# A change to a kernel

A Trainium2 kernel in raw Bass. Each change is traced through the code before it is run; then its result is given, and at the end why.

## The inputs

From the reference program:

~~~python
D_MODEL = 1024
BATCH = 1
SEQ = 256
DEPTH = 2
CTX_LEN = 256
GRID_W = 64
N_MOD = 9
D_FF = 2816
NORM_EPS = 1e-6
RWKV_HEAD = 64
D_RWKV = 3 * D_MODEL // 4
RWKV_HEADS = D_RWKV // RWKV_HEAD
DECAY_RANK = 64
ICLR_RANK = 64
GATE_RANK = 128
DECAY_SCALE = 0.606531
GN_EPS = 64e-5
D_FOURIER = D_MODEL // 4
FOURIER_GROUPS = 4
FOURIER_GROUP = D_FOURIER // FOURIER_GROUPS
D_A_IN = 3 * D_RWKV + DECAY_RANK + ICLR_RANK + GATE_RANK
D_EVEN_IN = D_A_IN + D_FOURIER
D_MIX_EVEN = D_RWKV + D_FOURIER
D_CONV = 3 * D_MODEL // 4
CONV_WIDTH = 31
POOL_WIDTHS = (2, 4, 8, 16)
D_POOL = D_MODEL // 4
POOL_GROUP = D_POOL // len(POOL_WIDTHS)
D_ODD_IN = 2 * D_CONV + D_POOL
D_MIX_ODD = D_CONV + D_POOL
HEAD_DIM = 64
ATTN_GROUPS = ((128, 1), (512, 4), (2048, 16))
N_GROUPS = len(ATTN_GROUPS)
HEADS_PER_GROUP = 6
N_ATTN_HEADS = N_GROUPS * HEADS_PER_GROUP
ATTN_WIDTH = N_ATTN_HEADS * HEAD_DIM
ATTN_OUT_WIDTH = HEADS_PER_GROUP * HEAD_DIM
NUM_BUCKETS = 32
MAX_DISTANCE = 2048
def setup_inputs(seed=0):
    out = dict(first_inputs(seed))
    for name, value in second_inputs(seed + 1).items():
        if name != "x":
            out[name + "_2"] = value
    return out
def setup_inputs(seed=0):
    import zlib
    import numpy as np
    out = dict(_drawn_inputs(seed))
    spreads = {}
    factors = {'ctx': 3.959,
     'c_ctx': 5.756,
     'e_k_k': 7.526,
     'e_gn_w': 7.342,
     'e_gn_b': 28.0,
     'o_conv_b': 8.0,
     'o_cnorm_g': 6.131,
     'o_pool_scale': 4.365,
     'rel_bias_2': 8.0,
     'b_in_2': 8.0}
    for name, (base, spread) in spreads.items():
        noise = np.random.default_rng([zlib.crc32(name.encode()), seed]).standard_normal(out[name].shape)
        drawn = base * np.exp(spread * noise) if base else spread * noise
        out[name] = __import__('jax').numpy.asarray(drawn.astype(out[name].dtype))
    for name, factor in factors.items():
        out[name] = (out[name] * factor).astype(out[name].dtype)
    return out
~~~

## The kernel

This version passes the check below. Parts that the changes do not touch are left out, as marked.

~~~python
from contextlib import ExitStack, contextmanager
import numpy as np
import concourse.bass as bass
from concourse import mybir
F32 = mybir.dt.float32
ALU = mybir.AluOpType
ACT = mybir.ActivationFunctionType
AX_X = mybir.AxisListType.X
P = 128
D = 1024
KD = D // P
SEQ = 256
DFF = 2816
KF = DFF // P
RW = 768
KR = RW // P
NMOD = 9
DS = 0.606531
GN_EPS = 64e-5
CONVW = 31
POOLW = (2, 4, 8, 16)
LAT = SEQ // P
BOTH_TILES = range(6, 19)
HEADS = 6
GROUPS = ((128, 1), (512, 4), (2048, 16))
RET_H = 4
ALPHA = 4 ** 0.25
NEG = -1.0e30
RING = 4
SLOT = 2048
DOWN_SLOT = 11 * P
STREAM = []
ADA_TILES = 72
ADA_PAIRS = 2 * ADA_TILES // 2
ADA_RING = 4
ADA_FIRST = 8
ADA_SHIFT = ADA_FIRST // 2
ADA_ORDER = tuple(range(KD, 2 * KD)) + tuple(range(KD)) + tuple(range(2 * KD, 2 * ADA_TILES))
ADA_DOWN = 6
def _ffn(name, gate_up, up, down, l):
    return [(name + "_gu", 22, 1, "quarters", gate_up, l, up), (name + "_down", 16, 2, "down", down, l, 0)]
def _seven(name, gate_up, up, down, l):
    return [(name + "_gu", 22, 1, "quarters", gate_up, l, up), (name + "_down", 12, 3, "quarters_down", down, l, 0)]
SEVEN = ("f2_0", "f1_1", "f2_1", "fx_0", "fx_1")
STREAM += _ffn("f1_0", "ffn1_w_gu", DFF, "ffn1_w_down", 0)
STREAM += [("e_in", 11, 1, "cols", "e_w_in", 0, 0), ("e_out", 4, 1, "cols", "e_w_out", 0, 0)]
STREAM += _seven("f2_0", "ffn2_w_gu", DFF, "ffn2_w_down", 0) + _seven("f1_1", "ffn1_w_gu", DFF, "ffn1_w_down", 1)
STREAM += [("o_in", 6, 1, "pair", "o_w_in", 0, RW), ("o_q", 1, 1, "cols", "o_w_in", 0, 2 * RW),
           ("o_out", 4, 1, "cols", "o_w_out", 0, 0)]
STREAM += _seven("f2_1", "ffn2_w_gu", DFF, "ffn2_w_down", 1)
for _l in range(2):
    STREAM += [(f"qk_a{_l}", 9, 1, "quarters_cols", "w_in_2", _l, 0), (f"v_a{_l}", 5, 1, "quarters_cols", "w_in_2", _l, 2304),
               (f"qk_r{_l}", 8, 1, "quarters_cols", "w_in_2", _l, 3456), (f"v_r{_l}", 8, 1, "cols", "w_in_2", _l, 5504),
               (f"g_r{_l}", 8, 1, "quarters_cols", "w_in_2", _l, 7552), (f"gate{_l}", 8, 1, "quarters_cols", "w_in_2", _l, 9600),
               (f"ap{_l}", 4, 1, "flat", "w_attn_proj_2", _l, 0), (f"rp{_l}", 8, 1, "tall", "w_ret_proj_2", _l, 0),
               (f"out{_l}", 4, 1, "cols", "w_out_2", _l, 0)]
    STREAM += _seven(f"fx_{_l}", "w_ffn_gate_2", "w_ffn_up_2", "w_ffn_down_2", _l)
WEIGHTS = ("ffn1_w_gu", "ffn1_w_down", "ffn2_w_gu", "ffn2_w_down", "e_w_in", "e_w_out", "o_w_in", "o_w_out",
           "w_in_2", "w_attn_proj_2", "w_ret_proj_2", "w_out_2", "w_ffn_gate_2", "w_ffn_up_2", "w_ffn_down_2")
SLOT_USED = {"cols": SLOT, "pair": SLOT, "down": DOWN_SLOT, "tall": SLOT, "flat": 3 * 256, "quarters": SLOT, "quarters_cols": SLOT,
             "quarters_down": SLOT}
class Stage:
    pass
def place_stages():
    table, slot, group = {}, 0, 0
    for name, slots, per_group, cut, matrix, layer, col in STREAM:
        st = Stage()
        st.slots, st.per_group, st.cut, st.matrix, st.layer, st.col = slots, per_group, cut, matrix, layer, col
        st.first, st.group = slot, group
        table[name] = st
        slot, group = slot + slots, group + slots // per_group
    return table
ST = place_stages()
VEC = {}
_at = 0
for _name, _n in [("ada_b", 2 * 144), ("norm_g", 2 * 48), ("final_g", KD), ("mu", 20), ("w0", 12),
                  ("a0", 12), ("k_k", 6), ("k_a", 6), ("r_k", 6), ("gn_w", 6), ("gn_b", 6), ("conv_w", 6 * CONVW),
                  ("conv_b", 6), ("cnorm_g", 6), ("pool_scale", 2), ("b_in", 2 * 66), ("ln", 2 * 4 * KD),
                  ("eps6", 1), ("eps5", 1), ("gneps", 1), ("cond", 2 * KD)]:
    VEC[_name] = (_at, _n)
    _at += _n
NVEC = _at
class Steps:
    def __init__(self, known):
        self.known, self.found, self.count, self.open = known, {}, {}, {}
        self.sems = {}
    def step(self, name):
        engine = name.split(".")[0]
        assert name not in self.found, name
        self.count[engine] = self.count.get(engine, 0) + 1
        self.found[name] = [self.count[engine], 0]
        if engine in self.open:
            self.open[engine].append(name)
        return self.sems[engine], 1
    def past(self, name, i=0):
        if self.known is None:
            return self.sems[name.split(".")[0]], 1
        at, per = self.known[name]
        return self.sems[name.split(".")[0]], (at + per * i if per else at)
    @contextmanager
    def loop(self, eng, engine, turns):
        start = self.count.get(engine, 0)
        self.open[engine] = []
        with eng.Fori(0, turns) as i:
            yield i
        per = self.count.get(engine, 0) - start
        for name in self.open.pop(engine):
            self.found[name][1] = per
        self.count[engine] = start + per * turns
class Slot:
    def __init__(self, st, i, j):
        self.i = i
        self.l = RING * i + j
        self.n = st.first + j + RING * i
        self.pos = (st.first + j) % RING
        self.turn = (st.first + j) // RING + i
        g = j // st.per_group
        self.group = st.group + g + (RING // st.per_group) * i
        self.par = (st.group + g) % 2
        self.opens = j % st.per_group == 0
        self.closes = j % st.per_group == st.per_group - 1
        self.half = j % st.per_group
        self.item = g + (RING // st.per_group) * i
def program(nc, A, known):
    S = Steps(known)
    step, past = S.step, S.past
    with ExitStack() as ctx:
        def sb(name, *shape):
            return ctx.enter_context(nc.sbuf_tensor(name, [P, *shape], F32))
        def sem(name):
            return ctx.enter_context(nc.semaphore(name))
        ring = sb("ring", RING, SLOT)
        h = sb("h", 2, KD, SEQ)
        y = sb("y", 2, KD, SEQ)
# ... lines 135 to 147 left out
        ps = ctx.enter_context(nc.psum_tensor("ps", [P, 8, 512], F32))
# ... lines 149 to 159 left out
        def V(name, k=0, n=1):
            at = VEC[name][0]
            if isinstance(k, int):
                return vec[:, at + k:at + k + n]
            return vec[:, bass.ds(k + at, n)]
        for e in ("pe", "dve", "act", "pool"):
            S.sems[e] = sem(f"{e}_step")
        cond_in = sem("cond_in")
        ada_landed = [sem(f"ada{k}_landed") for k in range(ADA_RING)]
        shift_landed = [sem(f"shift{k}_landed") for k in range(ADA_SHIFT)]
        wide_summed = sem("wide_weights_summed")
        landed = [sem(f"slot{k}_landed") for k in range(RING)]
# ... lines 172 to 215 left out
        def hidden_tile(l):
            return l // 2 + 11 * (l % 2)
        def pairs_of(s, name):
            return (4, 0) if name.endswith("_gu") else (min(4, 11 - 4 * s.half), 4 * s.half)
        def quarter(s, i, n=4):
            return ring[:, s.pos, 512 * i:512 * i + n * P]
        def summed_at(s, name):
            return 34 * SEVEN.index(name.rsplit("_", 1)[0]) + (22 if name.endswith("_down") else 0) + s.l + 1
        BEFORE = {"n1": "f1_0_down", "n2": "e_out", "n3": "f2_0_down", "n4": "f1_1_down", "n5": "o_out", "n6": "f2_1_down"}
        def updated(name, g):
            return ST[name].group + g + 3
        def squares_of(name):
            return (y[:, 0:2], 1) if name == "n1" else (squares.unsqueeze(1), 2)
        PROJECTIONS = {"qk_a": (0, 0), "v_a": (9, None), "qk_r": (14, 18), "g_r": (22, 34), "gate": (30, 50)}
        def stage_of(name):
            return name[:-1], int(name[-1])
        def projected_at(s, name):
            base, l = stage_of(name)
            return 38 * l + PROJECTIONS[base][0] + s.l + 1
        def bias_at(s, name):
            base, l = stage_of(name)
            return 66 * l + PROJECTIONS[base][1] + 2 * s.l
        def projection_sums(s, name):
            return (late_sums if name[0] == "g" else early_sums)[:, s.n % 2]
        def projection_quads(s, name):
            return (late_quads if name[0] == "g" else early_quads)[:, s.n % 2]
        def quarters_bank(s):
            return ps[:, 2 * s.par:2 * s.par + 2, :].rearrange("p a b -> p (a b)").rearrange("p (a t) -> p a t", t=P)
        def seven_slots(name):
            return [(s, name + part) for part in ("_gu", "_down") for s in slots_flat(name + part)]
        def released(name):
            return ST[name].group + 2
# ... lines 248 to 304 left out
        CONV_PE = 2
        CONV_DVE = KR - CONV_PE
# ... lines 307 to 315 left out
        quads = take(2, 8, P)
        ada_shifts = arena[:, 0:ADA_SHIFT * 2 * D].rearrange("p (n c d) -> p n c d", n=ADA_SHIFT, c=2)
        cursor[0] = KF * 512
        wide_in_sums = take(4, 4, SEQ)
        wide_sums = take(2, 4, 512)
        wide_quads = take(2, 8, SEQ)
        ada_ring = take(ADA_RING, 2, D)
        cond = take(2, D)
        ada_products = take(2, D)
        cursor[0] = 0
        qk_a = take(18, SEQ)
        v_a = take(2, 1280)
        qk_r = take(16, SEQ)
        v_r = take(2, 2048)
        g_r = take(16, SEQ)
        gates = take(16, SEQ)
        brow = take(1280 + 2048)
        strip = take(18, SEQ)
        scratch_at = cursor[0]
        sc_sb = take(2, 3 * SEQ)
        pt_sb = take(6, P)
        a_m, a_nm, a_l, a_rl = take(2), take(2), take(2), take(2)
        rot_a, rot_b = take(2, SEQ), take(2, SEQ)
        cursor[0] = scratch_at
        st_sb = take(2, SEQ)
        o_sb = take(4, SEQ)
        o_sq = take(4, SEQ)
        o_rs = take(SEQ)
        cursor[0] = 15360
        early_sums, early_quads, row_steps = take(2, 4, 512), take(2, 4, P), take(5, P)
        cursor[0] = 0
        late_sums, late_quads = take(2, 4, 512), take(2, 4, P)
        h_sums = y[:, 0].rearrange("p k t -> p (k t)").rearrange("p (i j t) -> p i j t", i=4, j=4)
        y_a = h[:, 1, 0:6, :].rearrange("p a b -> p (a b)")[:, 0:3 * SEQ].rearrange("p (a b) -> p a b", a=3)
        rope = h[:, 1, 6:8, :]
        decay = y[:, 1].rearrange("p (h m) t -> p h m t", m=2)
        def tile_of(s, m, n=SEQ):
            return ps[:, s.par, m * SEQ:(m + 1) * SEQ] if n == SEQ else ps[:, 2 * s.par + m, 0:n]
        def tiles_of(s):
            return ps[:, s.par, :].rearrange("p (m t) -> p m t", m=2)
        def seg2(bank, n=1):
            return ps[:, bank, :].rearrange("p (s t) -> p s t", s=2)
        shift_rows = sg[:].rearrange("p a b -> p (a b)")
        dist_bias = pt_sb.rearrange("p a b -> p (a b)")[:, 0:512]
        strips = bass.AP(A["scratch"].tensor, 255, [[511, P], [P * 512, 18], [1, SEQ]])
        UNITS = 2 * KR
        LEVELS = 6
        ORDER = ((2, 3, 0, 1), (3, 2, 1, 0))
        FIRST, SECOND = slice(0, 64), slice(64, P)
        def unit(u):
            return 0 <= u < UNITS
        def sides(u):
            return (FIRST, SECOND) if u % 2 == 0 else (SECOND, FIRST)
        def readout_of(p):
            t = KR - 1 if p == UNITS + 1 else (p - 4) // 2 if p % 2 == 0 else -1
            return t if 0 <= t < KR else None
        QT = [(hd, qt) for hd in range(HEADS) for qt in range(2)]
        HALVES = 32
        def attention_at(i):
            due = lambda n: n // 2 if n % 2 == 0 and 0 <= n < 2 * len(QT) else None
            return due(i), due(i - 3), due(i - 5)
        def retention_at(i):
            return [(i - at) // 6 if (i - at) % 6 == 0 and 0 <= (i - at) // 6 < RET_H else None for at in (1, 3, 4, 5, 6, 7)]
        CONV_BANKS = (2, 3)
        CONV_ORDER = (0, 1, 4, 5, 2, 3)
        def landed_by(name, s):
            return 16 * (s.turn + 1)
        def ada_turn(pair):
            return (pair if pair < ADA_SHIFT else pair - ADA_SHIFT) // ADA_RING
        def wide_bank(s):
            return ps[:, 4 * s.par:4 * s.par + 4, :].rearrange("p a b -> p (a b)").rearrange("p (a t) -> p a t", t=SEQ)
        def ada_sum_of(n):
            return n + min(n + 1, 5 * KD)
        block = ctx.enter_context(nc.Block())
        @block.sync
        def _(sp):
            sp.dma_start(h[:], A["x"]).then_inc(x_in, 16)
            for name, *_rest in STREAM:
                used = SLOT_USED[ST[name].cut]
                for s in slots(sp, "sp", name, peel=(name == "f1_0_gu")):
                    if name == "f1_0_gu" and isinstance(s.n, int) and 0 < s.n < RING:
                        sp.wait_ge(shift_landed[ADA_SHIFT - 1], 16)
                    if not (isinstance(s.n, int) and s.n < RING):
                        sp.wait_ge(slots_used, s.n - (RING - 1))
                    sp.dma_start(ring[:, s.pos, 0:used],
                                 A[f"w_{name}"][bass.ds(s.l, 1)].rearrange("a p c -> p (a c)")).then_inc(landed[s.pos], 16)
            for k in range(0, KD, 2):
                sp.wait_ge(*past(f"act.final{k + 1}"))
                sp.dma_start(A["out"][:, k:k + 2], h[:, 0, k:k + 2]).then_inc(out_done, 16)
            sp.wait_ge(out_done, 16 * KD // 2)
        @block.gpsimd
        def _(pool):
            pool.dma_start(cond.rearrange("p a b -> p (a b)"), A["cond"].to_broadcast([P, 2 * D])).then_inc(cond_in, 16)
            pool.dma_start(vec[:], A["vec"]).then_inc(vec_in, 16)
            for n in range(ADA_RING):
                pool.dma_start(ada_ring[:, n], A["ada_t"][n]).then_inc(ada_landed[n], 16)
            for n in range(ADA_SHIFT):
                pool.dma_start(ada_shifts[:, n], A["ada_t"][ADA_SHIFT + n]).then_inc(shift_landed[n], 16)
            for n in range(2 * ADA_SHIFT, ADA_PAIRS):
                last_of = n - ADA_RING if n - ADA_RING >= 2 * ADA_SHIFT else n - ADA_RING - ADA_SHIFT
                pool.wait_ge(*past(f"dve.ada_sum{ada_sum_of(2 * last_of + 1)}"))
                pool.dma_start(ada_ring[:, n % ADA_RING], A["ada_t"][n]).then_inc(ada_landed[n % ADA_RING], 16)
            pool.wait_ge(psum_free, released("e_in"))
            pool.dma_start(masks, A["masks"]).then_inc(even_in, 16)
            pool.dma_start(dft, A["dft"]).then_inc(even_in, 16)
            nc.gpsimd.memset(shift_pad, 0.0).then_inc(*step("pool.pad_zero"))
            pool.dma_start(ups, A["ups"][0]).then_inc(ups_in, 16)
            pool.wait_ge(psum_free, released("e_out"))
            nc.gpsimd.memset(t_inv, 0.0).then_inc(*step("pool.t_zero"))
            pool.wait_ge(even_in, 32)
            def level_of(u, lev):
                mask = level_mask[:, u % 2, lev].unsqueeze(1).to_broadcast([P, 8, 64])
                nc.gpsimd.tensor_tensor(am[:, lev % 2].rearrange("p h c t -> p (h c) t"),
                                        n_own[:, u % 2].rearrange("p h c t -> p (h c) t"), mask,
                                        ALU.mult).then_inc(*step(f"pool.am{u}_{lev}"))
            for p in range(-1, UNITS):
                if unit(p):
                    for lev in range(2, LEVELS):
                        pool.wait_ge(*past(f"pe.x{p}_{lev - 2}"))
                        if lev == 2:
                            pool.wait_ge(*past(f"dve.tt{p}_0"))
                        level_of(p, lev)
                if unit(p + 1):
                    if (p + 1) % 2 == 0 and p > 0:
                        pool.wait_ge(*past(f"pe.up{(p + 1) // 2}"))
                        pool.dma_start(ups, A["ups"][(p + 1) // 2 + 1]).then_inc(ups_in, 16)
                    elif p == -1:
                        pool.wait_ge(*past("pe.up0"))
                        pool.dma_start(ups, A["ups"][1]).then_inc(ups_in, 16)
                    if unit(p):
                        pool.wait_ge(*past(f"pe.x{p}_{LEVELS - 2}"))
                    pool.wait_ge(*past(f"act.n_own{p + 1}"))
                    level_of(p + 1, 0)
                    if unit(p):
                        pool.wait_ge(*past(f"pe.x{p}_{LEVELS - 1}"))
                    level_of(p + 1, 1)
            pool.wait_ge(ups_in, 16 * (KR + 1))
            taps_made = [0]
            def two_taps():
                i = 2 * taps_made[0]
                if i < CONV_PE * CONVW:
                    at = VEC["conv_w"][0] + CONV_DVE * CONVW + i
                    nc.gpsimd.tensor_tensor(taps[:, i:i + 2], ident[:].unsqueeze(1).to_broadcast([P, 2, P]),
                                            vec[:, at:at + 2].unsqueeze(2).to_broadcast([P, 2, P]), ALU.mult) \
                        .then_inc(*step(f"pool.tap{taps_made[0]}"))
                    taps_made[0] += 1
            def weight_sums(name, normed, part=("_gu", "_down")):
                for s, stage in seven_slots(name):
                    if not stage.endswith(part):
                        continue
                    if stage.endswith("_gu") and s.l == 2:
                        pool.wait_ge(*past(f"dve.{normed}_y{KD - 1}"))
                    if name in ("f2_0", "f1_1") and s.l > 3:
                        two_taps()
                    n = pairs_of(s, stage)[0]
                    both, less, rest = (w_sums[:, s.pos, i, 0:n * P] for i in (0, 1, 3))
                    pool.wait_ge(landed[s.pos], landed_by(stage, s))
                    nc.gpsimd.tensor_tensor(both, quarter(s, 2, n), quarter(s, 3, n), ALU.add) \
                        .then_inc(*step(f"pool.both_{s.key}"))
                    pool.wait_ge(*past(f"pool.both_{s.key}"))
                    nc.gpsimd.tensor_tensor(less, both, quarter(s, 0, n), ALU.subtract) \
                        .then_inc(*step(f"pool.less_{s.key}"))
                    pool.wait_ge(*past(f"pool.less_{s.key}"))
                    nc.gpsimd.tensor_tensor(rest, quarter(s, 1, n), less, ALU.subtract).then_inc(pool_summed, 1)
            pool.wait_ge(*past(f"dve.mixed{KR - 1}"))
            weight_sums("f2_0", "n2")
            weight_sums("f1_1", "n3")
            pool.wait_ge(psum_free, released("o_in"))
            pool.dma_start(pool_params, A["pool_params"]).then_inc(pool_in, 16)
            weight_sums("f2_1", "n5", ("_gu",))
            pool.wait_ge(psum_free, released("f2_1_gu"))
            pool.dma_start(rope, A["rope"]).then_inc(two_in, 16)
            pool.dma_start(decay, A["decay"]).then_inc(two_in, 16)
            pool.dma_start(sc_sb[0:32, 0, 0:512], A["onehot"]).then_inc(two_in, 16)
            pool.dma_start(sc_sb[0:32, 0, 512:530], A["rel_bias"]).then_inc(two_in, 16)
            pool.dma_start(sc_sb[0:18, 1, 0:512], A["distmask"]).then_inc(two_in, 16)
            weight_sums("f2_1", "n5", ("_down",))
            for l in range(2):
                if l:
                    pool.wait_ge(psum_free, released("g_r0"))
                pool.dma_start(brow, A["brow"][l:l + 1, :].to_broadcast([P, 3328])).then_inc(brow_in, 16)
                pool.wait_ge(psum_free, released(f"out{l}"))
                weight_sums(f"fx_{l}", f"ln{l}0")
        @block.tensor
        def _(pe):
            mm = nc.tensor.matmul
            def linear(name, x, n, kts=KD, tiles=2, ready=None, behind=None, half_ready=None):
                st = ST[name]
                for s in (slots_flat(name) if ready or behind else slots(pe, "pe", name)):
                    pe.wait_ge(landed[s.pos], landed_by(name, s))
                    if half_ready and s.l < 2:
                        pe.wait_ge(*past(half_ready(s.l)))
                    if s.opens:
                        pe.wait_ge(psum_free, s.group + 1)
                    for m in range(tiles):
                        for k in range(kts):
                            if ready and s.l == 0 and m == 0:
                                pe.wait_ge(*past(ready(k)))
                            w = ring[:, s.pos, (k * tiles + m) * P:(k * tiles + m + 1) * P]
                            if n == SEQ:
                                out, rhs_ = tile_of(s, m), x(k + kts * s.half)
                            else:
                                out, rhs_ = seg2(2 * s.par + m), x(k + kts * s.half)
# ... lines 519 to 531 left out
            def sum_tiles(name, parts, out, ready):
                for k, part in enumerate(parts):
                    if ready(k):
                        pe.wait_ge(*past(ready(k)))
                    last = mm(out, ones[:], part, start=(k == 0), stop=(k == len(parts) - 1))
                last.then_inc(*step(f"pe.{name}"))
            def idle_products(n):
                for _ in range(n):
                    mm(ps[:, 7, 0:P], ones[:], blk[:], start=True, stop=True)
# ... lines 541 to 550 left out
                def behind(g):
                    if g:
                        group(g - 1)
                    if g == groups - 1:
                        group(g)
# ... lines 556 to 563 left out
                def behind(g):
                    if g:
                        group(g - 1)
                    if g == 3:
                        group(g)
# ... lines 569 to 576 left out
            REGION = {1: 0, 2: 1, 6: 2, 7: 3, 4: 4, 5: 5, 3: 6}
# ... lines 578 to 692 left out
            def at(hd, c):
                return slice((4 * hd + c) * 64, (4 * hd + c) * 64 + 64)
# ... lines 695 to 738 left out
            def part(lo, hi=None):
                return ps[:, 2, lo:lo + P if hi is None else hi]
# ... lines 741 to 796 left out
            def chunk_step(u, n):
                if unit(u):
                    (chunk_rhs, chunk_u, chunk_y)[n % 3](u, n // 3)
# ... lines 800 to 807 left out
            def key_norm(t):
                pe.wait_ge(*past(f"act.kk_sq{t}"))
                pe.wait_ge(*past(f"act.sig{t}"))
                mm(ps[:, 3, :], blk[:], kk, start=True, stop=True).then_inc(*step(f"pe.kk_sum{t}"))
            def values_tok(t):
                pe.wait_ge(*past(f"act.sig{t}"))
                for c in range(4):
                    last = nc.tensor.transpose(ps[:, 4, c * P:(c + 1) * P], z_a[:, 12 + t, c * P:(c + 1) * P], ident[:])
                last.then_inc(*step(f"pe.v_tok{t}"))
# ... lines 817 to 887 left out
            def readout_mean(t):
                pe.wait_ge(*past(f"act.y_ch{t}"))
                mm(ps[:, 7, 0:SEQ], blk[:], y_ch, start=True, stop=True).then_inc(*step(f"pe.gn_sum{t}"))
            def readout_var(t):
                pe.wait_ge(*past(f"act.gn_sq{t}"))
                mm(ps[:, 5, 0:SEQ], blk[:], gn_sq, start=True, stop=True).then_inc(*step(f"pe.gn_var{t}"))
            def bonus_sum(t):
                pe.wait_ge(*past(f"dve.bonus{t}"))
                pe.wait_ge(*past(f"dve.t{2 * t}_0"))
                mm(ps[:, 4, 0:SEQ], blk[:], bonus, start=True, stop=True).then_inc(*step(f"pe.coef{t}"))
# ... lines 898 to 982 left out
            for l in range(2):
# ... lines 984 to 1018 left out
                HALF = ((1, 2, 5, 7), (6, 3, 4))
# ... lines 1020 to 1092 left out
                def ret_var(hd):
                    pe.wait_ge(*past(f"act.osq{l}_{hd}"))
                    for vt in range(4):
                        last = mm(ps[:, 7, SEQ:2 * SEQ], ones[:], o_sq[:, vt], start=(vt == 0), stop=(vt == 3))
                    last.then_inc(*step(f"pe.ovar{l}_{hd}"))
# ... lines 1098 to 1139 left out
            def square(name, g, segs=1):
                sq, tiles = squares_of(name)
                act.wait_ge(psum_free, updated(BEFORE[name], g))
                f(sq[:, :, tiles * g:tiles * g + tiles], h[:, 0:segs, tiles * g:tiles * g + tiles, :], ACT.Square) \
                    .then_inc(*step(f"act.{name}_sq{g}"))
            def norm(name, segs, l, idx, final=False):
                act.wait_ge(*past(f"pe.{name}_sum"))
                f(rs[:, 0:segs], seg2(4)[:, 0:segs], ACT.Sqrt, bias=V("eps6"), scale=1.0 / D) \
                    .then_inc(*step(f"act.{name}_std"))
                for k in range(KD):
                    if name == "n0" and k == 0:
                        act.wait_ge(*past("pe.shifts"))
                        f(shift_rows[0:2], ps[0:2, 6:8, :].rearrange("p a b -> p (a b)"), ACT.Copy).then_inc(*step("act.shifts"))
                        act.wait_ge(*past("dve.n0_shift"))
                    act.wait_ge(*past(f"dve.{name}_y{k}"))
                    if final:
                        last = f(h[:, 0, k], y[:, 0, k], ACT.Copy)
                    else:
                        for sgm in range(segs):
                            last = f(y[:, sgm, k], y[:, sgm, k], ACT.Identity,
                                     bias=mod[:, l, 3 * idx, k, sgm:sgm + 1])
                    last.then_inc(*step(f"act.{name}_y{k}"))
# ... lines 1162 to 1208 left out
            def key_square(t):
                act.wait_ge(*past(f"dve.kkr{t}"))
                f(kk, kkr, ACT.Square).then_inc(*step(f"act.kk_sq{t}"))
            def x_copy(u, lev):
                act.wait_ge(*past(f"pe.x{u}_{lev}"))
                rows = slice(0, P) if lev < LEVELS else sides(u)[1]
                f(flat(x_sb)[rows], ps[rows, 0, :], ACT.Copy).then_inc(*step(f"act.x{u}_{lev}"))
            def rhs_copy(u, j):
                if unit(u):
                    act.wait_ge(*past(f"pe.rhs{u}_{j}"))
                    f(rhs, ps[:, 2, 0:P], ACT.Copy).then_inc(*step(f"act.rhs{u}_{j}"))
# ... lines 1220 to 1231 left out
            def gate_values(t):
                act.wait_ge(*past(f"pe.up{t}"))
                f(g_sb[t % 3], ps[:, 7, 0:SEQ], ACT.Copy).then_inc(*step(f"act.g{t}"))
                act.wait_ge(*past(f"pe.v_tok{t}"))
                f(v_tok[:, t % 2].rearrange("p c t -> p (c t)"), ps[:, 4, :], ACT.Copy).then_inc(*step(f"act.v_tok{t}"))
            def key_std(t):
                act.wait_ge(*past(f"dve.kk_max{t}"))
                f(kk, kk, ACT.Sqrt).then_inc(*step(f"act.kk_std{t}"))
# ... lines 1240 to 1250 left out
            def tok_copies(u):
                for what, bank, dst in (("b_tok", 3, b_tok), ("k_tok", 4, k_tok)):
                    act.wait_ge(*past(f"pe.{what}{u}"))
                    last = f(dst[:, u % 3].rearrange("p c t -> p (c t)"), ps[:, bank, :], ACT.Copy)
                last.then_inc(*step(f"act.k_tok{u}"))
            def strict_copies(u):
                lo, hi = sides(u)
                act.wait_ge(*past(f"pe.strict{u}"))
                f(n_own[:, u % 2].rearrange("p h c t -> p h (c t)"), ps[:, 5:8:2, 0:256], ACT.Copy)                     .then_inc(*step(f"act.n_own{u}"))
                f(n_off[lo, u % 2].rearrange("p h c t -> p h (c t)"), ps[lo, 5:8:2, 256:512], ACT.Copy)                     .then_inc(*step(f"act.n_off{u}"))
# ... lines 1261 to 1329 left out
            def squared(k):
                act.wait_ge(*past(f"dve.conv{k}_{CONVW - 1}"))
                f(u_sq[:, k], u_acc[:, k], ACT.Square).then_inc(*step(f"act.cn_sq{k}"))
# ... lines 1333 to 1364 left out
                def weights_copy(n):
                    act.wait_ge(*past(f"pe.pt{l}_{n}"))
                    nb = 3 * (QT[n][1] + 1)
                    f(pt_sb.rearrange("p a b -> p (a b)")[:, 0:nb * P],
                      ps[:, 5:7, :].rearrange("p a b -> p (a b)")[:, SEQ:SEQ + nb * P], ACT.Copy).then_inc(*step(f"act.pt{l}_{n}"))
# ... lines 1370 to 1375 left out
                def first_product(s, name):
                    act.wait_ge(slots_used, s.n + 1)
                    f(projection_quads(s, name)[:, 3], quarters_bank(s)[:, 0], ACT.Identity, bias=V("b_in", bias_at(s, name))) \
                        .then_inc(*step(f"act.{s.key}_one"))
# ... lines 1380 to 1434 left out
        def _(v):
            tt, ts, stt = nc.vector.tensor_tensor, nc.vector.tensor_scalar, nc.vector.scalar_tensor_tensor
            links = [0]
            def link(ins):
                links[0] += 1
                name = f"dve.link{links[0]}"
                ins.then_inc(*step(name))
                return name
            def norm(name, segs, gains, behind_first=None, meanwhile=None):
                if meanwhile:
                    whole_sum(*meanwhile)
                v.wait_ge(*past(f"act.{name}_std"))
                nc.vector.reciprocal(rs[:, 0:segs], rs[:, 0:segs]).then_inc(*step(f"dve.{name}_rstd"))
                v.wait_ge(*past(f"dve.{name}_rstd"))
                for k in range(KD):
                    for sgm in range(segs):
                        last = stt(y[:, sgm, k], h[:, sgm, k], gains(k, sgm), rs[:, sgm], ALU.mult, ALU.mult)
                    last.then_inc(*step(f"dve.{name}_y{k}"))
                    if k == 2 and behind_first:
                        behind_first()
# ... lines 1455 to 1466 left out
            def projection_slots(l):
                return [(s, f"{n}{l}") for n in PROJECTIONS for s in slots_flat(f"{n}{l}")]
            def whole_sum(s, name):
                for part in range(3):
                    projection_sum(s, name, part)
            def own_sum(s, stage):
                n = pairs_of(s, stage)[0]
                v.wait_ge(landed[s.pos], landed_by(stage, s))
                tt(w_sums[:, s.pos, 2, 0:n * P], quarter(s, 0, n), quarter(s, 2, n), ALU.subtract).then_inc(dve_summed, 1)
            def first_own_sums(name):
                for s, stage in seven_slots(name)[0:2]:
                    own_sum(s, stage)
# ... lines 1479 to 1510 left out
                def hidden(s):
                    v.wait_ge(*past(f"act.{s.key}"))
                    v.wait_ge(psum_free, s.group + 3)
                    tt(hid1[:, hidden_tile(s.l), 0], sg[:, s.par, 0:SEQ], quads[:, s.par, 0:2].rearrange("p a t -> p (a t)"),
                       ALU.mult).then_inc(*step(f"dve.{s.key}_hid"))
# ... lines 1516 to 1573 left out
                def finish(item, tiles):
                    for m in (0, 1):
                        k = 2 * item + m
                        last = stt(h[:, 0, k], tiles[:, m], gate[:, l, which, k, 0:1], h[:, 0, k], ALU.mult, ALU.add)
                    last.then_inc(psum_free, 1)
                return finish
            def scaled_sum(item, tiles):
                hv = h[:, 0, 2 * item:2 * item + 2, :]
                stt(hv, hv, ALPHA, tiles, ALU.mult, ALU.add).then_inc(psum_free, 1)
# ... lines 1583 to 1590 left out
            SHIFT_SUMS = range(2 * ADA_FIRST, 2 * (ADA_FIRST + KD))
            def adaln(count):
                for n in range(ada_at[0], min(ada_at[0] + count, 2 * ADA_TILES)):
                    l, col = divmod(ADA_ORDER[n], ADA_TILES)
                    if n % 2 == 0:
                        v.wait_ge(ada_landed[n // 2 % ADA_RING], 16 * (ada_turn(n // 2) + 1))
                    for sgm in range(2 if l == 0 and col < 5 * KD else 1):
                        m = ada_sums[0]
                        if m >= 2 and m - 2 not in SHIFT_SUMS:
                            v.wait_ge(*past(f"dve.ada_sum{m - 2}"))
                        nc.vector.tensor_tensor_reduce(
                            ada_products[:, m % 2], ada_ring[:, n // 2 % ADA_RING, n % 2], cond[:, sgm], 1.0,
                            V("ada_b", 144 * l + 2 * col + sgm), ALU.mult, ALU.add,
                            mod[:, l, col // KD, col % KD, sgm:sgm + 1]).then_inc(*step(f"dve.ada_sum{m}"))
                        ada_sums[0] = m + 1
                    assert m == ada_sum_of(n)
                    ada_at[0] = n + 1
            def gain_of(l, c):
                v.wait_ge(*past(f"dve.ada_sum{ada_sum_of(ADA_TILES * l + KD * (3 * c + 2) - 1 if l + c else KD - 1)}"))
                stt(gain[:, l, c].rearrange("p k s -> p (k s)"), mod[:, l, 3 * c + 1].rearrange("p k s -> p (k s)"), 1.0,
                    V("norm_g", 48 * l + 16 * c, 16), ALU.add, ALU.mult).then_inc(*step(f"dve.gain{l}_{c}"))
            def gate_of(l, c):
                v.wait_ge(*past(f"dve.ada_sum{ada_sum_of(ADA_TILES * l + KD * (3 * c + 3) - 1)}"))
                ts(gate[:, l, c].rearrange("p k s -> p (k s)"), mod[:, l, 3 * c + 2].rearrange("p k s -> p (k s)"),
                   1.0 if c == 1 else 0.5, None, ALU.mult).then_inc(*step(f"dve.gate{l}_{c}"))
            adaln(ADA_FIRST)
            gain_of(0, 0)
            v.wait_ge(*past("dve.gain0_0"))
            def first_shifts():
                v.wait_ge(*past("pe.shifts_t"))
                tt(mod[:, 0, 0].rearrange("p k s -> p (k s)"), ps[:, 5, 0:2 * KD], V("ada_b", 0, 2 * KD), ALU.add) \
                    .then_inc(*step("dve.n0_shift"))
            gains = lambda l, idx: (lambda k, sgm: gain[:, l, idx, k, sgm:sgm + 1])
            v.wait_ge(x_in, 16)
            norm("n0", 2, gains(0, 0), behind_first=first_shifts)
            ada_at[0], ada_sums[0] = ADA_FIRST + KD, SHIFT_SUMS.stop
            wide = list(slots_flat("f1_0_gu"))
            def wide_weight_sums(s, part):
                both, less, own, rest = (wide_sums[:, s.par, i] for i in range(4))
                if part == 0:
                    v.wait_ge(landed[s.pos], landed_by("f1_0_gu", s))
                    tt(both, quarter(s, 2), quarter(s, 3), ALU.add).then_inc(*step(f"dve.both_{s.key}"))
                    tt(own, quarter(s, 0), quarter(s, 2), ALU.subtract)
                    v.wait_ge(*past(f"dve.both_{s.key}"))
                    tt(less, both, quarter(s, 0), ALU.subtract).then_inc(*step(f"dve.less_{s.key}"))
                else:
                    v.wait_ge(*past(f"dve.less_{s.key}"))
                    tt(rest, quarter(s, 1), less, ALU.subtract).then_inc(wide_summed, 1)
            def wide_input_sums():
                near, far = y[:, :, 0:4], y[:, :, 4:8]
                v.wait_ge(*past(f"act.n0_y{KD - 1}"))
                tt(wide_in_sums[:, 0], near[:, 1], near[:, 0], ALU.subtract).then_inc(*step("dve.wide_in5"))
                tt(wide_in_sums[:, 2], far[:, 1], near[:, 1], ALU.subtract)
                v.wait_ge(*past("dve.wide_in5"))
                tt(wide_in_sums[:, 1], far[:, 1], wide_in_sums[:, 0], ALU.subtract).then_inc(*step("dve.wide_in6"))
                v.wait_ge(*past("dve.wide_in6"))
                tt(wide_in_sums[:, 3], far[:, 0], wide_in_sums[:, 1], ALU.subtract).then_inc(*step("dve.wide_in4"))
            def wide_tiles(s):
                bank, quad = wide_bank(s), wide_quads[:, s.par]
                ahead = wide[s.l + 2] if s.l + 2 < len(wide) else None
                v.wait_ge(*past(f"act.{s.key}_one"))
                tt(quad[:, 2:5:2], quad[:, 7:8].to_broadcast([P, 2, SEQ]), bank[:, 1:3], ALU.add) \
                    .then_inc(*step(f"dve.{s.key}_one"))
                if ahead:
                    wide_weight_sums(ahead, 0)
                v.wait_ge(*past(f"dve.{s.key}_one"))
                tt(quad[:, 6], quad[:, 4], bank[:, 5], ALU.add).then_inc(*step(f"dve.{s.key}_three"))
                tt(quad[:, 5], quad[:, 4], bank[:, 3], ALU.add).then_inc(*step(f"dve.{s.key}_two"))
                v.wait_ge(*past(f"dve.{s.key}_three"))
                tt(quad[:, 3], quad[:, 6], bank[:, 6], ALU.add).then_inc(*step(f"dve.{s.key}_gate"))
                v.wait_ge(*past(f"dve.{s.key}_two"))
                tt(quad[:, 0:2], quad[:, 5:6].to_broadcast([P, 2, SEQ]), bank[:, 4:6], ALU.add).then_inc(psum_free, 1)
                if ahead:
                    wide_weight_sums(ahead, 1)
            wide_input_sums()
            for s in wide[1:3]:
                wide_weight_sums(s, 0)
                wide_weight_sums(s, 1)
            for s in wide:
                tile = hid[:, hidden_tile(s.l)].rearrange("p s t -> p (s t)")
                if s.l == 0:
                    v.wait_ge(*past(f"act.{s.key}"))
                    tt(tile, sg[:, s.par], ps[:, 4 * s.par + 1, :], ALU.mult).then_inc(psum_free, 1)
                    adaln(2)
                    continue
                wide_tiles(s)
                if s.l < 20:
                    adaln(1 if s.l < 11 else 2)
                v.wait_ge(*past(f"act.{s.key}"))
                v.wait_ge(psum_free, s.group + 3)
                last = tt(tile, sg[:, s.par], wide_quads[:, s.par, 0:2].rearrange("p a t -> p (a t)"), ALU.mult)
                if s.l >= 20:
                    last.then_inc(*step(f"dve.f1_0_hidden{s.l - 20}"))
                else:
                    adaln(1 if s.l < 11 else 2)
            gate_of(0, 0)
            v.wait_ge(*past("dve.gate0_0"))
            for s in slots_flat("f1_0_down"):
                if s.closes:
                    v.wait_ge(slots_used, s.n + 1)
                    for sgm in range(2):
                        hv = h[:, sgm, s.item, :]
                        last = stt(hv, ps[:, 2 * s.par, sgm * SEQ:(sgm + 1) * SEQ], gate[:, 0, 0, s.item, sgm:sgm + 1], hv,
                                   ALU.mult, ALU.add)
                    last.then_inc(psum_free, 1)
                adaln(ADA_DOWN)
                if s.l == 13:
                    for l in range(2):
                        for c in range(3):
                            if (l, c) != (0, 0):
                                gain_of(l, c)
                                gate_of(l, c)
            v.wait_ge(*past("dve.gate1_2"))
            norm("n1", 2, gains(0, 1))
            ts(omu, V("mu", 0, 20), -1.0, 1.0, ALU.mult, ALU.add)
            ts(omka, V("k_a", 0, 6), -1.0, 1.0, ALU.mult, ALU.add)
            ts(hmu, V("mu", 0, 20), 0.5, None, ALU.mult).then_inc(*step("dve.mus"))
            v.wait_ge(*past("dve.mus"))
            v.wait_ge(*past("pool.pad_zero"))
            for s in slots_flat("e_in"):
                v.wait_ge(slots_used, s.n + 1)
                tiles = (2 * s.l, 2 * s.l + 1)
                if tiles[0] >= 20:
                    nc.vector.tensor_copy(z_f, ps[:, 2 * s.par:2 * s.par + 2, 0:SEQ]).then_inc(psum_free, 1)
                    continue
                pad, t_ = shift_pad[:, s.par], shift_t[:, s.par]
                if all(n in BOTH_TILES for n in tiles):
                    segs, cuts = 2, [(slice(0, 2), 2)]
                elif not any(n in BOTH_TILES for n in tiles):
                    segs, cuts = 1, [(slice(0, 2), 1)]
                else:
                    segs, cuts = 2, [(slice(0, 1), 2), (slice(1, 2), 1)]
                for ms, n in cuts:
                    last = nc.vector.tensor_copy(
                        pad[:, ms, 0:n, 1:SEQ + 1],
                        ps[:, 2 * s.par:2 * s.par + 2, :].rearrange("p m (s t) -> p m s t", s=2)[:, ms, 0:n])
                last.then_inc(psum_free, 1)
                v.wait_ge(psum_free, s.group + 3)
                for ms, n in cuts:
                    last = tt(t_[:, ms, 0:n], pad[:, ms, 0:n, 0:SEQ], pad[:, ms, 0:n, 2:SEQ + 2], ALU.add)
                last.then_inc(*step(f"dve.{s.key}_t"))
                v.wait_ge(*past(f"dve.{s.key}_t"))
                for m in range(2):
                    n = 2 if tiles[m] in BOTH_TILES else 1
                    ts(t_[:, m, 0:n], t_[:, m, 0:n], hmu[:, tiles[m]:tiles[m] + 1], None, ALU.mult) \
                        .then_inc(*step(f"dve.{s.key}_h{m}"))
                for m in range(2):
                    n = 2 if tiles[m] in BOTH_TILES else 1
                    v.wait_ge(*past(f"dve.{s.key}_h{m}"))
                    last = stt(z_a[:, tiles[m], 0:n * SEQ].rearrange("p (s t) -> p s t", s=n),
                               pad[:, m, 0:n, 1:SEQ + 1], omu[:, tiles[m]:tiles[m] + 1], t_[:, m, 0:n], ALU.mult, ALU.add)
                last.then_inc(*step(f"dve.{s.key}_z"))
            v.wait_ge(*past("dve.e_in_u9_z"))
            v.wait_ge(psum_free, released("e_out"))
            nc.vector.memset(mid[:], 0.0).then_inc(*step("dve.z_done"))
            v.wait_ge(*past("act.four_out"))
            v.wait_ge(*past("act.mix_acts"))
            four_eight = lambda bank: ps[:, bank, :].rearrange("p (n t) -> p n t", n=8)
            eight = lambda ap: ap.rearrange("p h c t -> p (h c) t")
            eye_eight = eye64.unsqueeze(1).to_broadcast([P, 8, 64])
            def r_of(t):
                return z_a[:, t, 0:SEQ]
            def scaled_key(t):
                ts(kkr, z_a[:, 6 + t, :], V("k_k", t), None, ALU.mult).then_inc(*step(f"dve.kkr{t}"))
            def level_done(u, lev):
                q = u % 2
                v.wait_ge(*past(f"pe.t{u}_{lev}"))
                tt(eight(tri[:, q]), eight(tri[:, q]), four_eight(0), ALU.subtract).then_inc(*step(f"dve.t{u}_{lev}"))
                v.wait_ge(*past(f"pe.tt{u}_{lev}"))
                tt(eight(tri_t[:, q]), eight(tri_t[:, q]), four_eight(1), ALU.subtract).then_inc(*step(f"dve.tt{u}_{lev}"))
            def first_blocks_t(u):
                v.wait_ge(*past(f"pool.am{u}_0"))
                tt(eight(tri_t[:, u % 2]), eye_eight, eight(am[:, 0]), ALU.subtract).then_inc(*step(f"dve.tt{u}_0"))
            def first_blocks(u):
                v.wait_ge(*past(f"pe.x{u}_0"))
                tt(eight(tri[:, u % 2]), eye_eight, four_eight(7), ALU.subtract).then_inc(*step(f"dve.t{u}_0"))
            def joined(u):
                lo, hi = sides(u)
                v.wait_ge(*past(f"pe.tt{u}_{LEVELS}"))
                ts(t_inv[lo, u % 2, :, :, hi].rearrange("p h c t -> p (h c) t"),
                   ps[lo, 1, :].rearrange("p (n t) -> p n t", n=8), -1.0, None, ALU.mult).then_inc(*step(f"dve.t_off{u}"))
            def minus_u(u, j):
                if unit(u):
                    v.wait_ge(*past(f"pe.u{u}_{j}"))
                    ts(nu_sb, ps[:, 2, P:2 * P], -1.0, None, ALU.mult).then_inc(*step(f"dve.u{u}_{j}"))
            def chunk_out(u, j):
                if unit(u):
                    v.wait_ge(*past(f"pe.y{u}_{j}"))
                    if j < 3:
                        stt(state, ps[:, 2, 256:384], carry[:, u % 3, j:j + 1], blk[:], ALU.mult, ALU.mult) \
                            .then_inc(*step(f"dve.state{u}_{j}"))
                    if j >= LAT:
                        nc.vector.tensor_copy(y_tok[:, u // 2 % 2, u % 2, ORDER[u % 2][j]], ps[:, 2, 384:512]) \
                            .then_inc(*step(f"dve.y{u}_{j}"))
            def sums(u):
                d = u % 2
                v.wait_ge(*past(f"act.sig{u // 2}" if d else f"act.sig_first{u // 2}"))
                if unit(u - 1):
                    v.wait_ge(*past(f"dve.carry{u - 1}"))
                nc.vector.tensor_tensor_scan(cum_f, scan_reset.rearrange("p a b -> p (a b)"), sig[:, d], 0.0,
                                             ALU.mult, ALU.add).then_inc(*step(f"dve.cum{u}"))
                v.wait_ge(*past(f"dve.cum{u}"))
                nc.vector.tensor_copy(mid[:, 0], cum[:, :, 63]).then_inc(*step(f"dve.mid{u}"))
                v.wait_ge(*past(f"dve.mid{u}"))
                tt(cum, cum, mid[:, 0].unsqueeze(2).to_broadcast([P, 4, P]), ALU.subtract).then_inc(*step(f"dve.cen{u}"))
                v.wait_ge(*past(f"dve.cen{u}"))
                tt(cum2_f, cum_f, sig[:, d], ALU.subtract).then_inc(*step(f"dve.cum2_{u}"))
            def key_scales(u):
                d, t = u % 2, u // 2
                if unit(u - 1):
                    v.wait_ge(*past(f"pe.k_mix{u - 1}"))
                ts(kd, rate[:, d], V("k_a", t), omka[:, t:t + 1], ALU.mult, ALU.add).then_inc(*step(f"dve.kd_a{u}"))
                tt(bb, kk, rate[:, d], ALU.mult).then_inc(*step(f"dve.bb{u}"))
            def key_of(u):
                d, t = u % 2, u // 2
                v.wait_ge(*past(f"dve.kd_a{u}"))
                tt(kd, kd, z_a[:, 6 + t, :], ALU.mult).then_inc(*step(f"dve.kd{u}"))
                v.wait_ge(*past(f"dve.kd{u}"))
                if d == 0:
                    nc.vector.tensor_copy(kdsum, kd[:, 0:SEQ]).then_inc(*step(f"dve.kdsum{u}"))
                else:
                    tt(kdsum, kdsum, kd[:, 0:SEQ], ALU.add).then_inc(*step(f"dve.kdsum{u}"))
                    v.wait_ge(*past(f"dve.kdsum{u}"))
                    stt(bonus, r_of(t), V("r_k", t), kdsum, ALU.mult, ALU.mult).then_inc(*step(f"dve.bonus{t}"))
            def scaled(u):
                d, g = u % 2, u % 3
                end = P - 1 if d == 0 else 0
                own, ex = (cum, cum2) if d == 0 else (cum2, cum)
                v.wait_ge(*past(f"act.exp{u}"))
                tt(kr[:, g, 0:4], kk.rearrange("p (c t) -> p c t", c=4), ex, ALU.mult)
                tt(kr[:, g, 4:6], r_of(u // 2).rearrange("p (c t) -> p c t", c=2), own[:, 0:2], ALU.mult)
                tt(bt, bb, p_inv_f, ALU.mult)
                tt(kt_, kd, p_inv_f, ALU.mult).then_inc(*step(f"dve.kt{u}"))
                for j in range(3):
                    last = tt(carry[:, g, j:j + 1], own[:, ORDER[d][j], end:end + 1],
                              mid[:, 1, ORDER[d][j + 1]:ORDER[d][j + 1] + 1], ALU.mult)
                last.then_inc(*step(f"dve.carry{u}"))
            def masked_lat(u):
                d, g = u % 2, u % 3
                v.wait_ge(*past(f"pe.k_lat{u}"))
                for hd in range(2):
                    last = tt(k_lat[:, g, hd].rearrange("p c a t -> p c (a t)"),
                              ps[:, (6, 3)[hd], :].rearrange("p (c x) -> p c x", c=2),
                              pair_mask[:, d].rearrange("p a t -> p (a t)").unsqueeze(1).to_broadcast([P, 2, 2 * P]),
                              ALU.mult)
                last.then_inc(*step(f"dve.k_lat{u}"))
            def masked_mix(u):
                d, g = u % 2, u % 3
# ... lines 1839 to 1993 left out
            DESTINATION = {"qk_a": qk_a, "qk_r": qk_r, "g_r": g_r, "gate": gates}
# ... lines 1995 to 2181 left out
_OUT = (D, SEQ)
def _trace(nc, shapes, known):
    A = {k: nc.dram_tensor(f"in_{k}", s, F32, kind="ExternalInput").ap() for k, s in shapes.items()}
    A["out"] = nc.dram_tensor("out_0", (P, KD, SEQ), F32, kind="ExternalOutput").ap()
    A["scratch"] = nc.dram_tensor("dist_scratch", (18, P, 512), F32, kind="Internal").ap()
    return {name: tuple(at) for name, at in program(nc, A, known).found.items()}
def _constants():
# ... lines 2189 to 2202 left out
    out["masks"] = np.concatenate([own.transpose(2, 0, 1, 3).reshape(P, -1), pair.transpose(2, 0, 1, 3).reshape(P, -1),
                                   reset.reshape(P, -1), np.tile(np.eye(64), (2, 1))], 1).astype(f)
# ... lines 2205 to 2233 left out
def _layout(x):
# ... lines 2235 to 2245 left out
    cols = np.asarray(x["ada_w"], f).transpose(0, 2, 1).reshape(2 * ADA_TILES, P, D)[list(ADA_ORDER)]
    arrays["ada_t"] = cols.reshape(ADA_PAIRS, 2, P, D).transpose(0, 2, 1, 3)
    rows = np.asarray(x["ada_w"], f)[0, :, 0:D].reshape(ADA_SHIFT, 2, P, D)
    arrays["ada_t"] = np.concatenate([arrays["ada_t"][:ADA_SHIFT], rows.transpose(0, 2, 1, 3), arrays["ada_t"][2 * ADA_SHIFT:]])
    arrays["cond"] = np.concatenate([np.asarray(x["c"][0], f), np.asarray(x["c_ctx"], f)])[None]
    for name, n_slots, per_group, cut, matrix, layer, col in STREAM:
# ... lines 2252 to 2280 left out
    def put(name, a):
        at, n = VEC[name]
        vec[:, at:at + n] = a
# ... lines 2284 to 2333 left out
~~~

## The check

Each version is built for the chip and then run in the instruction-level simulator with its race detector on. The run must end, and the outputs must be finite and agree with the reference within bounds. A version can fail by a data race, a semaphore race, a deadlock, NaN or inf, wrong values, a read of memory that it has not written, or a refusal by the build. The simulator fills memory that was never written with NaN and refuses most reads of bytes that still belong to an earlier tile.

## Change 1, to the kernel above

~~~diff
--- before.py
+++ after.py
@@ -36,7 +36,8 @@
 ADA_FIRST = 8
 ADA_SHIFT = ADA_FIRST // 2
 ADA_ORDER = tuple(range(KD, 2 * KD)) + tuple(range(KD)) + tuple(range(2 * KD, 2 * ADA_TILES))
-ADA_DOWN = 6
+ADA_DOWN, ADA_IN = 3, 4
+ADA_BEHIND = ADA_PAIRS - 10
 def _ffn(name, gate_up, up, down, l):
     return [(name + "_gu", 22, 1, "quarters", gate_up, l, up), (name + "_down", 16, 2, "down", down, l, 0)]
 def _seven(name, gate_up, up, down, l):
@@ -411,15 +412,18 @@
                 pool.dma_start(ada_ring[:, n], A["ada_t"][n]).then_inc(ada_landed[n], 16)
             for n in range(ADA_SHIFT):
                 pool.dma_start(ada_shifts[:, n], A["ada_t"][ADA_SHIFT + n]).then_inc(shift_landed[n], 16)
-            for n in range(2 * ADA_SHIFT, ADA_PAIRS):
-                last_of = n - ADA_RING if n - ADA_RING >= 2 * ADA_SHIFT else n - ADA_RING - ADA_SHIFT
-                pool.wait_ge(*past(f"dve.ada_sum{ada_sum_of(2 * last_of + 1)}"))
-                pool.dma_start(ada_ring[:, n % ADA_RING], A["ada_t"][n]).then_inc(ada_landed[n % ADA_RING], 16)
+            def ada_pairs(some):
+                for n in some:
+                    last_of = n - ADA_RING if n - ADA_RING >= 2 * ADA_SHIFT else n - ADA_RING - ADA_SHIFT
+                    pool.wait_ge(*past(f"dve.ada_sum{ada_sum_of(2 * last_of + 1)}"))
+                    pool.dma_start(ada_ring[:, n % ADA_RING], A["ada_t"][n]).then_inc(ada_landed[n % ADA_RING], 16)
+            ada_pairs(range(2 * ADA_SHIFT, ADA_BEHIND))
             pool.wait_ge(psum_free, released("e_in"))
             pool.dma_start(masks, A["masks"]).then_inc(even_in, 16)
             pool.dma_start(dft, A["dft"]).then_inc(even_in, 16)
             nc.gpsimd.memset(shift_pad, 0.0).then_inc(*step("pool.pad_zero"))
             pool.dma_start(ups, A["ups"][0]).then_inc(ups_in, 16)
+            ada_pairs(range(ADA_BEHIND, ADA_PAIRS))
             pool.wait_ge(psum_free, released("e_out"))
             nc.gpsimd.memset(t_inv, 0.0).then_inc(*step("pool.t_zero"))
             pool.wait_ge(even_in, 32)
@@ -1693,14 +1697,13 @@
                         last = stt(hv, ps[:, 2 * s.par, sgm * SEQ:(sgm + 1) * SEQ], gate[:, 0, 0, s.item, sgm:sgm + 1], hv,
                                    ALU.mult, ALU.add)
                     last.then_inc(psum_free, 1)
-                adaln(ADA_DOWN)
+                if s.l < 14:
+                    adaln(ADA_DOWN)
                 if s.l == 13:
-                    for l in range(2):
-                        for c in range(3):
-                            if (l, c) != (0, 0):
-                                gain_of(l, c)
-                                gate_of(l, c)
-            v.wait_ge(*past("dve.gate1_2"))
+                    for c in (1, 2):
+                        gain_of(0, c)
+                        gate_of(0, c)
+            v.wait_ge(*past("dve.gate0_2"))
             norm("n1", 2, gains(0, 1))
             ts(omu, V("mu", 0, 20), -1.0, 1.0, ALU.mult, ALU.add)
             ts(omka, V("k_a", 0, 6), -1.0, 1.0, ALU.mult, ALU.add)
@@ -1740,6 +1743,10 @@
                     last = stt(z_a[:, tiles[m], 0:n * SEQ].rearrange("p (s t) -> p s t", s=n),
                                pad[:, m, 0:n, 1:SEQ + 1], omu[:, tiles[m]:tiles[m] + 1], t_[:, m, 0:n], ALU.mult, ALU.add)
                 last.then_inc(*step(f"dve.{s.key}_z"))
+                adaln(ADA_IN)
+            for c in range(3):
+                gain_of(1, c)
+                gate_of(1, c)
             v.wait_ge(*past("dve.e_in_u9_z"))
             v.wait_ge(psum_free, released("e_out"))
             nc.vector.memset(mid[:], 0.0).then_inc(*step("dve.z_done"))
~~~

### Trace

**1. The diff, in order.**
- Constants: `ADA_DOWN` goes from 6 to 3. `ADA_IN = 4` and `ADA_BEHIND = ADA_PAIRS - 10` are new.
- gpsimd queue: the refill loop of `ada_ring` becomes `ada_pairs`. It is called for pairs 8 up to `ADA_BEHIND` before the `released("e_in")` wait, and for the rest after the first `ups` DMA. It touches `ada_ring`, `ada_landed` and the `dve.ada_sum` waits.
- Vector queue, f1_0_down: `adaln` runs only for `s.l < 14`, and the gains and gates of layer 0 alone are formed. The wait is now on `dve.gate0_2`.
- Vector queue, e_in: `adaln(ADA_IN)` follows each z slot, and the layer 1 gains and gates follow the loop.

**2. How many ada tiles are done, and where?** `2 * ADA_TILES` is 144. After n0, `ada_at[0]` is `ADA_FIRST + KD` = 16. In f1_0_gu, slot 0 adds 2, giving 18. Slots 1 to 10 add 1 in the middle and 1 at the end, so 20 in all, giving 38. Slots 11 to 19 add 2+2 each, 36 in all, giving 74. Slots 20 and 21 add none. f1_0_down adds 14 × 3 = 42, giving 116. In e_in, slot 10 has `tiles[0]` = 20 and leaves by `continue`; slots 0 to 9 call `adaln(4)`. Then 116 + 7 × 4 = 144 after slot 6, and the calls of slots 7 to 9 have an empty range. Every tile is computed.

**3. Odd counts.** With 3 per slot, f1_0_down starts at 74 and its second call starts at 77. The landing wait is taken only if `n % 2 == 0`. Tile 77 is the second half of pair 38, whose landing tile 76 already waited for on the same queue. The next pair begins at 78, which is even. In e_in, 116 is even and 4 per call keeps it so. The assertion `m == ada_sum_of(n)`: beyond n = 39 the formula is n + 40, and one sum per tile keeps the count in step. This holds.

**4. Does the gpsimd queue reach `pad_zero`?** `ADA_PAIRS` is 72, so `ADA_BEHIND` is 62. The first call issues pairs 8 to 61. Pair 8 has `last_of` = 0, since 4 is below 8 and 8 - 4 - 4 = 0; its wait is on tile 1, computed in `adaln(8)`. A middle pair, 40, waits for pair 36, tile 73, which f1_0_gu reaches. The last, 61, waits for pair 57, tile 115. Step 2 shows tile 115 done in f1_0_down slot 13, the final tile of that phase. The margin is zero, but it suffices. Then comes `released("e_in")` = 30 + 2 = 32, met when the down groups are freed. `pool.pad_zero` follows, and the vector wait on it before e_in is met.

**5. The second half of the refill.** Could e_in stall on pairs 62 to 71? e_in slot 0 uses tiles 116–119, pairs 58 and 59; slot 1 uses pairs 60 and 61; all were issued by the first call. Slot 2 needs pairs 62 and 63, whose refills wait for tiles 117 and 119, done in slot 0. Slot 6 needs pairs 70 and 71, which wait for pairs 66 and 67, tiles 133 and 135, done in slot 4. Nothing in e_in waits for a gpsimd step beyond `pad_zero`, so there is no cycle. `released("e_out")` comes after pair 71 and needs only e_in to finish.

**6. Landing semaphores.** Pair n and pair n+4 share `ada_landed[n % 4]`. The Trainium skill's DMA page warns that two DMAs in flight on one semaphore can meet a wait early. Here pair n+4 is issued only after the `ada_sum` that ended pair n, and that sum had waited for the whole landing. `ada_turn(62)` = 58 // 4 = 14, so the wait is for 240. Slot 2 has received pair 2 (turn 0), then 10, 14, …, 62, fourteen refills, and 15 × 16 = 240. It agrees.

**7. Gains and gates of layer 0.** `gate_of(0, 2)` waits for tile 8 × 9 - 1 = 71, computed in f1_0_gu; `gain_of(0, 2)` waits for tile 63. Both exist at slot 13. The n1 norm reads `gain[:, 0, 1]`; the wait on `dve.gate0_2` is a count past every earlier vector step, so it covers that gain. The e_out update reads `gate[:, 0, 1]`, covered likewise.

**8. Gains and gates of layer 1.** Is anything reading them before they are formed, now that the `gate1_2` wait has gone? `gate_of(1, 2)` waits for tile 72 + 71 = 143, done at e_in slot 6. The first use is the n4 norm of layer 1. Before that the vector queue waits on many later steps, such as `dve.cum{u}`; the counter is cumulative, so those values cannot be met until the `gate1_2` increment is in. ScalarE reads `mod[:, 1, …]` behind `dve.{name}_y{k}`, later still. This closes on `v.wait_ge(*past(f"dve.cum{u}"))`.

**9. Vector neighbours in e_in.** `adaln` writes `ada_products[:, m % 2]` and one column of `mod`, and waits for sum m-2 before reusing a half. It reads no PSUM. z_a's increment `dve.{s.key}_z` precedes it, and names such as `n` and `m` are local to `adaln`. The removed loop's `l` is not read by the printed lines that follow. The z_f copy in slot 10 comes after slots 7 to 9, whose `_t` waits stand beyond the last ada sum.

**10. Lifetimes in the arena.** `ada_ring`, `cond` and `ada_products` take words 23552–31743, 31744–33791 and 33792–35839 (11264 + three times 4096 before them). They used to be dead by f1_0_down slot 11; now they live until e_in slot 6. What is written meanwhile includes `masks`, `dft`, `ups`, `shift_pad`, `shift_t`, `z_a`. If one of these lay on the same words, the `masks` or `dft` DMA would race with the ada reads, since it waits only for `released("e_in")`. The placements of these buffers are in lines left out, so the overlap can be neither shown nor excluded. z_a as indexed spans 20 × 512 = 10240 words, which would fit below 23552 if it starts low.

**11. Later writers on that region.** `t_inv` is cleared behind `released("e_out")` = 43, reached only at z_f's copy, after all ada sums. `mid` is cleared after `gate_of(1, 2)` has waited for the last sum. For recurrence work on the vector queue the same order holds. The ScalarE waits ahead of its feature writes are in left-out code.

**12. Weighing.** The counts, refill waits, turns and moved gains all close. The split at pair 62 fits exactly the 116 tiles that f1_0_down finishes, and the last ten refills follow `pad_zero` and `ups`. The riskiest new access is `ada_products` and `ada_ring` being used during e_in beside the newly loaded `masks` and `dft`. Refill order closes on the `ada_sum` wait in `ada_pairs`; the address question rests on unseen lines. A data race there is the only fault left possible, and no printed line shows it. The forecast is a pass, with that reservation.

Verdict before the run: it passes the check (chance of passing: 66 in 100).

### Result

The version passed the check. It also gave the right result on a Trainium2 chip.

## Why change 1 passed

A near version deadlocked:

~~~text
DeadlockException: Deadlock detected!
simulate(): machine quiescent with 40 timeline(s) still parked — deadlock:
  Core 0: DVE waits for PL, PL waits for DVE.
  The program has branches, so an instruction said to be still to come may never run.
  Core 0: DVE is stuck at I-21368 (EventSemaphore, just before kernel.py:1723): pool_step (Sem103) is 0 and must be >= 1. PL I-1503 (Memset, kernel.py:421) would add 1, 
~~~

From that version to this one:

~~~diff
--- before.py
+++ after.py
@@ -38,4 +38,5 @@
 ADA_ORDER = tuple(range(KD, 2 * KD)) + tuple(range(KD)) + tuple(range(2 * KD, 2 * ADA_TILES))
 ADA_DOWN, ADA_IN = 3, 4
+ADA_BEHIND = ADA_PAIRS - 10
 def _ffn(name, gate_up, up, down, l):
     return [(name + "_gu", 22, 1, "quarters", gate_up, l, up), (name + "_down", 16, 2, "down", down, l, 0)]
@@ -412,8 +413,10 @@
             for n in range(ADA_SHIFT):
                 pool.dma_start(ada_shifts[:, n], A["ada_t"][ADA_SHIFT + n]).then_inc(shift_landed[n], 16)
-            for n in range(2 * ADA_SHIFT, ADA_PAIRS):
-                last_of = n - ADA_RING if n - ADA_RING >= 2 * ADA_SHIFT else n - ADA_RING - ADA_SHIFT
-                pool.wait_ge(*past(f"dve.ada_sum{ada_sum_of(2 * last_of + 1)}"))
-                pool.dma_start(ada_ring[:, n % ADA_RING], A["ada_t"][n]).then_inc(ada_landed[n % ADA_RING], 16)
+            def ada_pairs(some):
+                for n in some:
+                    last_of = n - ADA_RING if n - ADA_RING >= 2 * ADA_SHIFT else n - ADA_RING - ADA_SHIFT
+                    pool.wait_ge(*past(f"dve.ada_sum{ada_sum_of(2 * last_of + 1)}"))
+                    pool.dma_start(ada_ring[:, n % ADA_RING], A["ada_t"][n]).then_inc(ada_landed[n % ADA_RING], 16)
+            ada_pairs(range(2 * ADA_SHIFT, ADA_BEHIND))
             pool.wait_ge(psum_free, released("e_in"))
             pool.dma_start(masks, A["masks"]).then_inc(even_in, 16)
@@ -421,4 +424,5 @@
             nc.gpsimd.memset(shift_pad, 0.0).then_inc(*step("pool.pad_zero"))
             pool.dma_start(ups, A["ups"][0]).then_inc(ups_in, 16)
+            ada_pairs(range(ADA_BEHIND, ADA_PAIRS))
             pool.wait_ge(psum_free, released("e_out"))
             nc.gpsimd.memset(t_inv, 0.0).then_inc(*step("pool.t_zero"))
~~~

The weak point is a two-way dependence between the gpsimd and vector queues. The vector queue stops at `v.wait_ge(*past("pool.pad_zero"))` before e_in. The last refills of `ada_ring` wait for sums made inside e_in by `adaln(ADA_IN)`.

f1_0_gu ends at tile 73 and f1_0_down adds 14 × 3 = 42, so tile 115 is the last sum before that stop. Pair 61 waits for pair 57, tile 115. Pair 62 waits for pair 58, tile 117, which e_in makes. `ada_pairs(range(2 * ADA_SHIFT, ADA_BEHIND))`, with `ADA_BEHIND` 62, stops exactly there. The `pool.pad_zero` memset follows, and only then `ada_pairs(range(ADA_BEHIND, ADA_PAIRS))`.

The near version ran all pairs up to 71 in one loop ahead of the memset. Its message shows DVE stuck while `pool_step` is 0 and must be at least 1, with the increment due from PL I-1503 (Memset). The message adds that PL waits for DVE and breaks off before naming that wait; by the code it is the one for pair 62, since tile 115 is done when DVE stops there and tile 117 is not. The deciding rule comes from the code: each queue issues in order, so a wait ahead of the memset must not need a sum that stands behind the wait for that memset.

The trace in hindsight. The forecast was right, and step 4 decided it, with steps 2 and 5: 116 tiles before e_in, pair 61 waiting for tile 115, the later refills behind `pad_zero`. These recount correctly.

Step 6 is false in "Pair n and pair n+4 share `ada_landed[n % 4]`" for n from 0 to 7: pairs 4 to 7 land on `shift_landed`, and pairs 0 to 3 are followed by 8 to 11. The 240 stands.

Step 8 is false in "The first use is the n4 norm of layer 1": `weight_sums("f1_1", "n3")` puts n3 before layer 1's first FFN. The cumulative count still covers it.

Steps 10 and 11 left the arena overlap and ScalarE waits to unprinted lines; the race-checked pass and the right result on the chip settle them for this version.

To carry over. When work on one queue is moved past a wait on a second queue, find the first refill on the second queue that needs the moved work, and check that it is issued behind the step that this wait needs.
